# A change to a kernel

A Trainium2 kernel in Tile. Each change is traced through the code before it is run; then its result is given, and at the end why.

## The inputs

From the reference program:

~~~python
D_MODEL = 1024
BATCH = 1
SEQ = 1024
DEPTH = 1
N_MIXERS = 2
N_HGRN_LAYERS = (DEPTH + N_MIXERS - 1) // N_MIXERS
N_ATTN_LAYERS = (DEPTH - 1 + N_MIXERS - 1) // N_MIXERS
HGRN_HEAD_DIM = 128
HGRN_HEADS = D_MODEL // HGRN_HEAD_DIM
HGRN_CHUNK = 64
ATTN_HEADS = 16
ATTN_HEAD_DIM = D_MODEL // ATTN_HEADS
DILATED_GROUPS = ((128, 1), (512, 4), (2048, 16))
N_GROUPS = len(DILATED_GROUPS)
ATTN_BLOCK = 128
MLP_HIDDEN = 4 * D_MODEL
NORM_EPS = 1e-6
MIX_WIDTH = D_MODEL
CONV_WIDTH = MIX_WIDTH // 2
CONV_GROUPS = 8
CONV_K = 3
RET_WIDTH = MIX_WIDTH - CONV_WIDTH
RET_HEADS = 4
RET_HEAD_DIM = RET_WIDTH // RET_HEADS
RET_CHUNK = 128
ROPE_BASE = 10000.0
D_FF = 4 * D_MODEL
IN_COLS = 3 * CONV_WIDTH + 4 * RET_WIDTH
_drawn_inputs = setup_inputs
def setup_inputs(seed=0):
    out = dict(first_inputs(seed))
    for name, value in second_inputs(seed + 1).items():
        if name != "x":
            out[name + "_2"] = value
    return out
def setup_inputs(seed=0):
    import zlib
    import numpy as np
    out = dict(_drawn_inputs(seed))
    spreads = {}
    factors = {'hgrn_out_norm': 3.254, 'ret_norm_g_2': 3.215, 'norm_mlp': 2.721, 'conv_norm_g_2': 2.883}
    for name, (base, spread) in spreads.items():
        noise = np.random.default_rng([zlib.crc32(name.encode()), seed]).standard_normal(out[name].shape)
        drawn = base * np.exp(spread * noise) if base else spread * noise
        out[name] = __import__('jax').numpy.asarray(drawn.astype(out[name].dtype))
    for name, factor in factors.items():
        out[name] = (out[name] * factor).astype(out[name].dtype)
    return out
~~~

## The kernel

This version passes the check below. Parts that the changes do not touch are left out, as marked.

~~~python
from collections import defaultdict, deque
from contextlib import ExitStack
import numpy as np
import concourse.bacc as bacc
import concourse.bass as bass
import concourse.tile as tile
from concourse import mybir
from concourse.bass_utils import run_bass_kernel_spmd
F32 = mybir.dt.float32
F32R = mybir.dt.float32r
I32 = mybir.dt.int32
U8 = mybir.dt.uint8
AF = mybir.ActivationFunctionType
ALU = mybir.AluOpType
MUL, ADD, SUB, MAX = ALU.mult, ALU.add, ALU.subtract, ALU.max
AX = mybir.AxisListType
P = 128
T = 1024
D = 1024
KT = 8
HALF = 512
NCH = 8
EPS = 1e-6
HEAD_SCALE = float(np.float32(128.0) ** np.float32(-0.5))
N_SLOTS = 50
N_TMP = 8
N_LOOK = 2
N_SLABS = 204
FIRST_MLP, SECOND_MLP = 40, 140
# ... lines 30 to 37 stand in the diff
W2_FIRST_AT = (0, 0, 2, 2, 4, 4)
W2_AT = (5, 7, 9, 13, 12, 11)
LOAD_W_AT = (4, 3)
EIGHTH0_AT = (5, 12, 7, 15, 10, 17, 12, 15, 11, 17, 14, 18, 14, 18)
# ... lines 42 to 45 left out
COMBINE_AT = (13, 18, 23, 23)
INPUT_BY = "GGVV"
W1_FIRST_BY = "GGVV"
W1_BY = "VGVV"
# ... lines 50 to 63 stand in the diff
        self.ready = deque(range(n))
        self.where = {}
        self.count = 0
    def get(self, name, dt=F32, shape=(P, T)):
        if not self.ready:
            raise RuntimeError(f"no slot is left for {name}")
        i = self.ready.popleft()
        self.count += 1
        t = self.pool.tile(list(shape), dt, tag=f"s{i}", name=f"{name}_{self.count}")
        self.where[id(t)] = (i, t, name)
        return t
    def put(self, *tiles):
        for t in tiles:
            self.ready.append(self.where.pop(id(t))[0])
class Kernel:
    def __init__(self, tc, ctx, x, w, consts, masks, tab, out):
        self.tc, self.nc = tc, tc.nc
        self.low = self.nc.vector
        self.x_dram, self.w_dram, self.c_dram = x, w, consts
        self.m_dram, self.tab_dram, self.out_dram = masks, tab, out
        cp = ctx.enter_context(tc.tile_pool(name="consts", bufs=1))
        self.cp = cp
        self.sm = ctx.enter_context(tc.tile_pool(name="small", bufs=2))
        self.tp = ctx.enter_context(tc.tile_pool(name="tmp", bufs=N_TMP))
        self.slots = Slots(ctx.enter_context(tc.tile_pool(name="slots", bufs=1)), N_SLOTS)
# ... lines 89 to 94 left out
        self.split = {}
        self.next_load = 0
        self.next_split = 0
        self.next_use = 0
        self.look = N_LOOK
        self.limit = FIRST_MLP
        self.dram = ctx.enter_context(tc.tile_pool(name="dram", bufs=1, space=bass.MemoryType.DRAM))
    def by(self, letters):
        return [{"G": self.nc.gpsimd, "V": self.nc.vector}[c] for c in letters]
    def nm(self, s):
        self.n += 1
        return f"{s}{self.n}"
    def tmp(self, shape=(P, HALF), dt=F32):
        return self.tp.tile(list(shape), dt, tag="tmp", name=self.nm("tmp"))
    def bank(self, shape=(P, HALF)):
        return self.ps2.tile(list(shape), F32, tag="ps2", name=self.nm("ps"))
    def accb(self):
        return self.acc.tile([P, HALF], F32, tag="acc", name=self.nm("acc"))
    def col(self, i, n=1):
        return self.cs[:, i:i + n]
    def at(self, delay, fn):
        self.plan[self.slot + delay].append(fn)
    def tick(self):
        while self.slot in self.plan:
            for fn in self.plan.pop(self.slot):
                fn()
        self.slot += 1
# ... lines 122 to 130 left out
    def load_to(self, n):
        while self.next_load < n:
            self.load_next()
# ... lines 134 to 136 left out
        st = self.stage.pop(i)
        hi, lo = self.split[i] = (self.slots.get("hi", F32R), self.slots.get("lo", F32R))
        self.nc.scalar.copy(hi, st)
        self.low.tensor_tensor(lo, st, hi.bitcast(F32), op=SUB)
        self.slots.put(st)
    def split_of(self, src):
        hi = self.slots.get("hi", F32R)
        lo = self.slots.get("lo", F32R)
        self.nc.scalar.copy(hi, src)
        self.low.tensor_tensor(lo, src, hi.bitcast(F32), op=SUB)
        return hi, lo
    def use(self, n=1):
        i = self.next_use
        self.next_use += n
        while self.next_split < min(i + n, self.limit):
            self.split_next()
        for _ in range(self.next_split, min(i + max(n, self.look + 1), self.limit)):
            self.at(1, self.split_next)
        while self.next_load < min(i + max(n, self.look + 1) + 2, self.limit + 2):
            self.load_next()
        return [self.split.pop(j) for j in range(i, i + n)]
    def done(self, ws):
        for hi, lo in ws:
            self.slots.put(hi, lo)
    def mm3(self, ps, ah, al, bh, bl, start, stop):
        mm = self.nc.tensor.matmul
        mm(ps, lhsT=ah, rhs=bh, start=start, stop=False)
        mm(ps, lhsT=ah, rhs=bl, start=False, stop=False)
        mm(ps, lhsT=al, rhs=bh, start=False, stop=stop)
    def unit(self, w, src, half):
        hi, lo = w
        ps = self.accb()
        tk = slice(half * HALF, (half + 1) * HALF)
        for k in range(KT):
            xh, xl = src[k]
            c = slice(k * P, (k + 1) * P)
            self.mm3(ps, hi[:, c], lo[:, c], xh[:, tk], xl[:, tk], k == 0, k == KT - 1)
            if k == 3:
                self.tick()
        self.tick()
        return ps
    def unit_b(self, ws, src, pair, ps=None):
        if ps is None:
            ps = self.accb()
        for j in range(2):
            self.col_b(ws, src, 2 * pair + j, range(KT), ps[:, j * 256:(j + 1) * 256])
            self.tick()
        return ps
    def col_b(self, ws, src, t, ks, ps, ends=(0, KT - 1)):
        for k in ks:
            hi, lo = ws[k // 4]
            xh, xl = src[k]
            c = slice((k % 4) * 256, (k % 4 + 1) * 256)
            tk = slice(t * P, (t + 1) * P)
            self.mm3(ps, xh[:, tk], xl[:, tk], hi[:, c], lo[:, c], k == ends[0], k == ends[1])
    def rsqrt(self, ss, n, scale, square=False, engine=None):
        ve = engine or self.nc.vector
        ms = self.sm.tile([P, n], F32, tag=f"ms{n}", name=self.nm("ms"))
        z = self.sm.tile([P, n], F32, tag=f"z{n}", name=self.nm("z"), bufs=4)
        t = self.sm.tile([P, n], F32, tag=f"t{n}", name=self.nm("t"))
        dv = self.nc.vector
        dv.tensor_scalar(ms, ss, scale, EPS, op0=MUL, op1=ADD)
        dv.tensor_scalar(z.bitcast(I32), ms.bitcast(I32), -0.5, 1597463007.0, op0=MUL, op1=ADD)
        for _ in range(3):
# ... lines 201 to 211 left out
    def square_in(self, xt, j, half, sqs, gain=1.0, engine=None, late=False):
        tk = slice(half * HALF, (half + 1) * HALF)
# ... lines 214 to 221 left out
    def split_x(self, xt, gain, u, half, late=False):
        tk = slice(half * HALF, (half + 1) * HALF)
        uh, ul = u
# ... lines 225 to 228 left out
    def stats(self, sqs, chunks, ps=None):
# ... lines 230 to 242 left out
        ps = self.bank()
        self.nc.tensor.matmul(ps[:, :n * P], lhsT=self.cs[:, C_ONES:C_ONES + P], rhs=b[:, :n * P], start=True, stop=True)
        return ps
    def norm_rows(self, sqs, half, rb, square=False, delay=2, then=None):
        ps = self.stats(sqs, range(4 * half, 4 * half + 4))
        z = self.rsqrt(ps[:, 4 * half:4 * half + 4], 4, 1.0 / D, square)
        b = self.spread(z, 4)
        def fin():
            pr = self.turn(b)
            self.nc.scalar.copy(rb[:, half * HALF:(half + 1) * HALF], pr)
            if then is not None:
                then()
# ... lines 255 to 257 left out
        nc, S = self.nc, self.slots
# ... lines 259 to 261 left out
        ac = self.ac[:, h % 2 * 256:(h % 2 + 1) * 256]
        st = {"off": 0}
# ... lines 264 to 402 left out
        for i, fn in enumerate((diag, level0, level1, level2)):
# ... lines 404 to 406 left out
        for i, fn in enumerate((krt, states, outs, scale, final)):
# ... lines 408 to 436 left out
    def outputs(self, a3, v, qx, s):
        nc = self.nc
        banks = []
# ... lines 440 to 450 left out
    def head_norm(self, banks):
        nc = self.nc
        ss = self.sm.tile([P, 8], F32, tag="ss8", name=self.nm("ss"))
        for g, ps in enumerate(banks):
            sq = self.tmp()
# ... lines 456 to 458 left out
    def scaled_heads(self, banks, z):
        nc = self.nc
        os_ = self.slots.get("os")
        for g, ps in enumerate(banks):
            for c in range(4):
                i = 4 * g + c
                nc.scalar.activation(os_[:, i * P:(i + 1) * P], ps[:, c * P:(c + 1) * P], AF.Copy,
                                     scale=z[:, i:i + 1])
        return os_
    def turn_heads(self, os_, on, gain):
        for g in range(2):
            ps = self.bank()
            for c in range(4):
                t = slice((4 * g + c) * P, (4 * g + c + 1) * P)
                self.nc.tensor.transpose(ps[:, c * P:(c + 1) * P], os_[:, t], self.ident)
            self.nc.scalar.activation(on[:, g * HALF:(g + 1) * HALF], ps, AF.Copy, scale=gain)
    def times_rb(self, ps, half):
        z = self.tmp()
# ... lines 477 to 485 stand in the diff
            nc.vector.tensor_tensor(z, sg, on()[:, tk], op=MUL)
            nc.scalar.copy(yh[:, tk], z)
        def low():
            nc.vector.tensor_tensor(yl[:, tk], z, yh[:, tk].bitcast(F32), op=SUB)
            if done is not None:
                done()
        self.at(GATE_AT[0], product)
        self.at(GATE_AT[1], low)
    def values(self, ps, pair, vs, zs):
        for j in range(2):
            self.values1(ps[:, j * 256:(j + 1) * 256], 2 * pair + j, vs, zs[pair // 2])
    def values1(self, ps, c, vs, z):
        for i in range(2):
            self.nc.scalar.activation(vs[i][:, c * P:(c + 1) * P], ps[:, i * P:(i + 1) * P],
                                      AF.Copy, scale=z[:, c % 4:c % 4 + 1])
    def run(self):
        nc, S = self.nc, self.slots
# ... lines 503 to 530 left out
        self.masks = self.cp.tile([P, M_N], U8, name="masks")
# ... lines 532 to 535 left out
        sm = self.cp
        lbx = self.col(C_LB, 8)
        e = sm.tile([P, 8], F32, name="lb_e")
        d = sm.tile([P, 8], F32, name="lb_d")
        self.lb = sm.tile([P, 8], F32, name="lb")
        self.omlb = sm.tile([P, 8], F32, name="omlb")
        self.c1 = sm.tile([P, 8], F32, name="c1")
# ... lines 543 to 549 stand in the diff
        self.on = [None] * 8
        zs = [None, None]
        vs = [S.get("v"), S.get("v")]
        ws = [(S.get("hi", F32R), S.get("lo", F32R)) for _ in range(2)]
        banks = [self.accb() for _ in range(4)]
        def split_w(k, n):
            hi, lo = ws[k // 4]
            c = slice((k % 4) * 256, (k % 4) * 256 + n)
            nc.scalar.copy(hi[:, c], wst[k // 4][:, c])
# ... lines 559 to 573 left out
        self.next_split = self.next_use = 2
# ... lines 575 to 577 left out
        for k in range(KT):
            self.square_in(x[k], k, 0, sqs)
        bp = [self.bank() for _ in range(2)]
        self.unit_b(ws, u, 2, bp[0])
        self.col_b(ws, u, 6, range(KT), bp[1][:, :256])
        zs[0] = self.norm_rows(sqs, 0, self.rb, delay=0)
        for k in range(KT):
            self.square_in(x[k], k, 1, sqs, engine=nc.vector)
        for t in range(4):
# ... lines 587 to 593 stand in the diff
                copy(self.masks[:, i * 384:(i + 1) * 384].rearrange("p (v c x) -> p v c x", v=6, x=8),
                     mf[:, i * 48:(i + 1) * 48].rearrange("p (v x) -> p v x", x=8)[:, :, None]
                     .to_broadcast([P, 6, NCH, 8]))
            copy(self.masks[:, M_16:M_DIAG].rearrange("p (c t) -> p c t", t=16),
# ... lines 598 to 608 stand in the diff
            for p in range(2):
                self.values(bp[p], 2 + p, vs, zs)
            S.put(*x, sqs)
        self.at(2, second_half)
        self.done(ws)
        for h in range(8):
            if h % 2 == 0 and h:
                vs = [S.get("v"), S.get("v")]
                ws = self.use(2)
# ... lines 618 to 642 left out
            self.done(ws)
        y = []
        for j in range(8):
            ws = self.use()
            for half in range(2):
                ps = self.unit(ws[0], u, half)
                if half == 0:
                    y.append((S.get("yh", F32R), S.get("yl", F32R)))
                self.gate(ps, half, lambda j=j: self.on[j], *y[j],
# ... lines 652 to 661 stand in the diff
        sp, us, rb = self.mixer2(x, u, st)
        self.mlp(sp, us, rb, False)
    PARTS = {"P1": ("A11", "B11"), "P2": ("A12", "B21"), "P3": ("S4", "B22"), "P4": ("A22", "T4"),
             "P5": ("S1", "T1"), "P6": ("S2", "T2"), "P7": ("S3", "T3")}
    def hilo(self, dst_hi, dst_lo, src):
        self.nc.scalar.copy(dst_hi, src)
        self.nc.vector.tensor_tensor(dst_lo, src, dst_hi.bitcast(F32), op=SUB)
    def expand(self, st, names, engines):
        S = self.slots
# ... lines 671 to 673 left out
        def blocks(key, pair, tiles):
# ... lines 675 to 686 left out
        if names == "A":
            def full():
                two("k_full", st["1"], ("A11", "A12"))
            def sums_f():
# ... lines 691 to 693 left out
            def sums_g():
# ... lines 695 to 700 left out
            def split_g():
                two("k_g", st["g"], ("S3", "S4"))
                S.put(st["g"])
# ... lines 704 to 719 left out
            def split_g():
                two("k_g", st["g"], ("T3", "T4"))
                S.put(st["g"])
# ... lines 723 to 730 left out
    def expand_at(self, s, offsets, before=None):
        left = [4]
        def step(n):
            if n == "full" and before is not None:
                before()
            s[n]()
            if n not in ("split_f", "split_g"):
                left[0] -= 1
                if not left[0]:
                    s["drop"]()
        for n, o in zip(self.STEPS, offsets):
            self.at(o, lambda n=n: step(n))
    def prep_w(self, i, offsets, by):
        st = {}
        def before():
            st["1"], st["2"] = self.stage.pop(i), self.stage.pop(i + 1)
        self.expand_at(self.expand(st, "A", self.by(by)), offsets, before)
        return st
    ORDER = ("P1", "P2", "P3", "P5", "P6", "P7", "P4")
    W_FREE = {"P2": ("k_full",), "P6": ("k_f",), "P7": ("k_g",), "P4": ("k_one",)}
    B_FREE = {"P1": ("k_one",), "P3": ("k_full",), "P6": ("k_f",), "P4": ("k_g",)}
    def group(self, w, bs, c0, out, free, second=("P2", "P5", "P7")):
        for name in self.ORDER:
            an, bn = self.PARTS[name]
            ps = self.bank() if name in second else self.accb()
            ah, al = w[an]
            for k, b in enumerate(bs):
                c = slice(c0 + k * P, c0 + (k + 1) * P)
                bh, bl = b[bn]
# ... lines 760 to 766 left out
    def project(self, y, x, gain, first):
        nc, S = self.nc, self.slots
        xs = [None] * KT
        sqs = S.get("sqs")
        sp = [self.dram.tile([P, T], F32, name=self.nm("xs"), tag=f"xs{j}") for j in range(KT)]
        us = [{} for _ in range(4)]
        n = 0
        v, p = nc.vector, nc.gpsimd
        base = (SECOND_MLP, FIRST_MLP)[first]
        self.look = 1
        A, B = slice(0, HALF), slice(HALF, T)
        def scaled(j, st, name, tk=slice(0, T)):
            if name not in st:
                st[name] = S.get("us")
            nc.scalar.activation(st[name][:, tk], xs[j][:, tk], AF.Copy, scale=self.col(gain + j))
            if tk.stop == T:
                nc.sync.dma_start(sp[j], xs[j])
# ... lines 784 to 796 stand in the diff
                        break
                    v.tensor_tensor(xs[j][:, tk], ps, xs[j][:, tk], op=ADD)
                    self.square_in(xs[j], n, half, sqs)
                    if kp == 3:
                        if j == 3 and half == 1:
                            self.at(0, lambda: scaled(3, us[3], "1"))
                        elif j == 7:
                            self.at(0, lambda: scaled(7, us[3], "2", A))
# ... lines 805 to 818 left out
        st = us[3]
# ... lines 820 to 824 left out
        hi, lo = st["k_full"] = (S.get("hi", F32R), S.get("lo", F32R))
# ... lines 826 to 833 left out
        sq = self.tmp()
# ... lines 835 to 842 left out
        rb = S.get("rb")
        self.rb_ready = False
        part = []
# ... lines 846 to 852 left out
            def fin():
                for h in range(2):
                    nc.scalar.copy(rb[:, h * HALF:(h + 1) * HALF], self.turn(b[h]))
                self.rb_ready = True
# ... lines 857 to 864 left out
    def mlp(self, sp, us, rb, first):
        nc, S = self.nc, self.slots
        v, p = nc.vector, nc.gpsimd
        base = (SECOND_MLP, FIRST_MLP)[first]
        dram = lambda name, n: [self.dram.tile([P, T], F32, name=self.nm(name), tag=f"{name}{j}") for j in range(n)]
# ... lines 870 to 877 left out
        w_next = self.w0
# ... lines 879 to 913 left out
        def hidden(i):
# ... lines 915 to 919 left out
            def done(r, h):
                if last:
                    save(hid[2 * (i - 14) + r], h, st[r][:, h * HALF:(h + 1) * HALF])
                    if (r, h) in ((0, 1), (1, 0)):
                        self.at(HIDDEN_AT[2], lambda: S.put(st.pop(r)))
                elif (r, h) == (0, 0):
                    save(parts["one"][i // 2], i % 2, st[0][:, A])
                elif (r, h) == (1, 1):
                    self.at(HIDDEN_AT[0], first)
                elif (r, h) == (1, 0):
                    self.at(HIDDEN_AT[1], second)
            def save(to, c, src):
                to = [t[:, c * HALF:(c + 1) * HALF] for t in to]
                if len(to) == 1:
                    nc.sync.dma_start(to[0], src)
                    return
                hi, lo = self.tmp(dt=F32R), self.tmp(dt=F32R)
                nc.scalar.copy(hi, src)
                def low():
                    v.tensor_tensor(lo, src, hi.bitcast(F32), op=SUB)
                    nc.sync.dma_start(to[0], hi.bitcast(F32))
                    nc.sync.dma_start(to[1], lo.bitcast(F32))
                self.at(HIDDEN_AT[2], low)
# ... lines 943 to 960 left out
            def emit(r, h, ps, other):
                tk = slice(h * HALF, (h + 1) * HALF)
                if r not in st:
                    st[r] = S.get("hq")
                t = st[r][:, tk]
                v.tensor_tensor(t, ps, other, op=ADD)
                def finish():
                    v.scalar_tensor_tensor(t, t, 0.0, rb[:, tk], op0=MAX, op1=MUL)
                    nc.scalar.activation(t, t, AF.Square)
                    done(r, h)
                waiting.append(finish)
                while self.rb_ready and waiting:
                    waiting.pop(0)()
# ... lines 974 to 983 left out
                    v.tensor_tensor(u2, ps, st["p1"], op=ADD)
                    t = self.tmp()
                    v.tensor_tensor(t, st["P5"], u2, op=ADD)
# ... lines 987 to 989 left out
                    v.tensor_tensor(u3, ps, st["u2"], op=ADD)
# ... lines 991 to 1016 left out
            def out(name, ps):
                if name in own and e == 0:
                    nc.scalar.copy(own[name], ps)
                else:
                    t = own.get(name, res.get(name))
                    v.tensor_tensor(t, ps, t, op=ADD)
# ... lines 1023 to 1065 left out
        S = self.slots
        v, p = self.nc.vector, self.nc.gpsimd
        a, b = accs[g]
        A, B = slice(0, HALF), slice(HALF, T)
        p1, u2, u3, p5 = a[:, A], a[:, B], b[:, A], b[:, B]
# ... lines 1071 to 1083 left out
        hi, lo = tail["ws"][2 * (g // 2) + j // 4]
        ps = self.accb()[:, :n]
# ... lines 1086 to 1093 left out
        nc, S = self.nc, self.slots
        sqs, sqg = S.get("sqs"), S.get("sqg")
        un = [None] * KT
        self.limit = SECOND_MLP
        self.look = N_LOOK
        self.next_split = self.next_use = nxt
# ... lines 1100 to 1128 left out
    def mlp_last(self, x, combine, tail):
        nc, S = self.nc, self.slots
# ... lines 1131 to 1133 left out
        for t0, n in ((0, 512), (512, 256), (768, 256)):
# ... lines 1135 to 1143 left out
            def stat(t0=t0, m=m, st=st):
# ... lines 1145 to 1153 left out
            for i, j in enumerate((0, 4, 1, 5, 2, 6, 3, 7)):
# ... lines 1155 to 1160 left out
                else:
                    sq = st["sq"] = self.tmp((P, n))
                    nc.scalar.activation(sq, x[j][:, tk], AF.Square)
                    if i < 7:
                        nc.gpsimd.tensor_tensor(sqs[:, tk], sqs[:, tk], sq, op=ADD)
            self.at(1, stat)
            self.at(3, turn)
            for j in range(8):
                self.at(4 + j // 2, lambda j=j, store=store: store(j))
# ... lines 1170 to 1186 stand in the diff
                nc.vector.tensor_tensor(t[:, tk], t[:, tk], rb[:, tk], op=MUL)
        def norms():
            z1 = self.rsqrt(ps1[:, :NCH], NCH, 1.0 / D)
            ps = self.stats(sqs[1], range(NCH), self.accb())
            m = self.sm.tile([P, NCH], F32, tag="m", name=self.nm("m"))
            nc.vector.tensor_tensor(m, z1, z1, op=MUL)
            nc.vector.tensor_tensor(m, m, ps[:, :NCH], op=MUL)
            z = self.rsqrt(m, NCH, 1.0 / D)
            nc.vector.tensor_tensor(z, z, z1, op=MUL)
            S.put(*sqs)
            for half in range(2):
                c = slice(4 * half, 4 * half + 4)
                zs[half] = z[:, c]
                b[half] = (self.spread(z[:, c], 4), self.spread(z1[:, c], 4))
        def fin(half):
            tk = slice(half * HALF, (half + 1) * HALF)
            nc.scalar.copy(rb[:, tk], self.turn(b[half][0]))
            nc.scalar.copy(rx[:, tk], self.turn(b[half][1]))
            rotate(half)
            if half == 1:
# ... lines 1207 to 1245 stand in the diff
                    sw = self.tmp()
                    nc.scalar.copy(sw[:64], ps[64:])
                    nc.scalar.copy(sw[64:], ps[:64])
                    nc.vector.tensor_tensor(dst[:, tk], ps, cos[:, tk], op=MUL)
# ... lines 1250 to 1340 stand in the diff
        cd = float(np.float32(gamma ** 128))
        def scores():
            a = st["a"] = S.get("a")
            dm = dx[:, h * P:(h + 1) * P]
            for g in range(2):
                ps = self.bank()
# ... lines 1347 to 1365 left out
        def outs():
            o = self.outputs(st["a"].rearrange("p (c t) -> p c t", t=P), v, q, st["s"])
            S.put(v, q, st["s"], st["a"])
            st["z"] = self.head_norm(o)
# ... lines 1370 to 1378 stand in the diff
    f32 = np.float32
    s = np.arange(P)
    w = s[:, None] % 32
    t = np.arange(32)
    masks = np.zeros((P, 144), f32)
    for i, b in enumerate(B4):
        for v, (src, dst) in enumerate(((0, 1), (1, 2), (2, 3), (0, 2), (1, 3), (0, 3))):
            to = t[t // b % 4 == dst]
            masks[:, i * 48 + v * 8:i * 48 + (v + 1) * 8] = (w // (4 * b) == to // (4 * b)) & (w // b % 4 == src)
    masks[:, 96:112] = w < 16
    masks[:, 112:] = w == t
    half = 64
# ... lines 1391 to 1397 stand in the diff
    idx = np.arange(P, dtype=np.float64)
    zeta = np.zeros((P, 4), f32)
    for h in range(4):
        diff = idx[None, :] - idx[:, None]
# ... lines 1402 to 1411 stand in the diff
    return w.reshape(2, 4, P, -1, 256).transpose(3, 0, 2, 1, 4).reshape(-1, P, 1024)
def kernel(**inputs):
    a = {k: np.asarray(v) for k, v in inputs.items()}
    f32 = np.float32
    wi = a["hgrn_w_in"][0]
    sq, sf, sg = slabs(wi[:, :1024]), slabs(wi[:, 1024:2048]), slabs(wi[:, 3072:])
    sv = slabs2(wi[:, 2048:3072])
    w = []
    for p in range(4):
        w += [sv[2 * p], sv[2 * p + 1], sf[2 * p], sq[2 * p], sf[2 * p + 1], sq[2 * p + 1]]
    pairs = [0, 4, 1, 5, 2, 6, 3, 7]
    w += list(sg) + [slabs(a["hgrn_w_out"][0])[j] for j in pairs]
    def mlp(w1, w2):
        w2 = w2.reshape(8, 2, 2, P, 2, 2, 2, P)
        return list(slabs(w1)) + list(w2[[*EIGHTHS, 7]].transpose(0, 5, 4, 3, 2, 6, 1, 7).reshape(32, P, 1024))
    w += mlp(a["mlp_w1"][0], a["mlp_w2"][0])
# ... lines 1428 to 1449 stand in the diff
    arrays, args = {}, []
    for name, v in (("x", xt), ("w", w), ("consts", consts), ("masks", masks), ("tab", tab)):
        v = np.ascontiguousarray(v)
        arrays[f"in_{name}"] = v
        args.append(nc.dram_tensor(f"in_{name}", v.shape, mybir.dt.from_np(v.dtype), kind="ExternalInput").ap())
    args.append(nc.dram_tensor("out_y", (KT, P, T), F32, kind="ExternalOutput").ap())
# ... lines 1456 to 1462 left out
~~~

## The check

Each version is built for the chip and then run in the instruction-level simulator with its race detector on. The run must end, and the outputs must be finite and agree with the reference within bounds. A version can fail by a data race, a semaphore race, a deadlock, NaN or inf, wrong values, a read of memory that it has not written, or a refusal by the build. The simulator fills memory that was never written with NaN and refuses most reads of bytes that still belong to an earlier tile. Tile gives a tile its slot at its first write; tiles of one tag take their slots in the order in which the code first writes them, while other ready work may be reordered; a deadlock over slots is found when the kernel is built. The race detector takes semaphore waits and drains, with what follows from them, as order. Queue order serves between TensorE's matmuls and transposes, except in the row-tile case below; on another engine it does not order a compute instruction's write after an earlier compute instruction's read, whatever the distance. It also counts as data races, when nothing orders them, two engines on one PSUM bank and 32-partition quadrant, reads included; two matmuls from different row tiles of one tiling mode into one bank and quadrant; and two Pool instructions in which different Q7 cores both read or both write the same 16 partitions, the cores being counted from each operand's start partition. A wait on an engine's compute instruction covers its earlier compute instructions. Most reads of SBUF or PSUM bytes last written under another tensor's name are refused, padding included.

## Change 1, to the kernel above

~~~diff
--- before.py
+++ after.py
@@ -30,8 +30,14 @@
 MLP_SLABS = 64
 SCAN_AT = (0, 0, 2, 5, 7, 8, 10, 12, 15, 16, 21, 24)
 RETENTION_AT = (2, 4, 5, 5, 13, 14)
-CONV_NORM_AT = (2, 4, 5)
-CONV_SPLIT_AT = (55, 56, 59, 59)
+BLOCKS_AT = (1, 3, 5, 6)
+T2_AT = (2, 2, 3, 3)
+G_AT = (1, 1, 2, 2)
+CONV_W0_AT = (0, 1, 2, 2, 2, 3)
+CONV_W_AT = (3, 4, 5, 5, 5, 6)
+NORM_AT = (0, 4, 5, 6, 7, 9)
+CONV_SPLIT_AT = (1, 2, 12, 13)
+LATE_SPLIT_AT = (3, 4)
 GATE_AT = (0, 1)
 INPUT_AT = (0, 0, 1, 4, 1, 3)
 W1_AT = (0, 3, 4, 4, 4, 4)
@@ -50,14 +56,16 @@
 W2_FIRST_BY = "GGVV"
 W2_BY = "GVGG"
 HIDDEN_BY = "GVVV"
+BLOCKS_BY = "GVGV"
+CONV_BY = "GGGG"
 EIGHTHS = (3, 0, 1, 2, 4, 5, 6)
 STORED_SPLIT = ("one",)
 B4 = (1, 4)
 M_16, M_DIAG, M_N = 768, 896, 1152
 C_IDENT, C_ONES = 0, 128
 C_NMIX, C_NMLP, C_NFIN, C_LB, C_ONORM, C_N1, C_N2, C_FIN = (256 + 8 * i for i in range(8))
-C_CW, C_CG, C_RG, C_ZETA, C_BLK = 320, 332, 336, 340, 344
-C_N = 346
+C_CW, C_CG, C_RG, C_ZETA = 320, 332, 336, 340
+C_N = 344
 class Slots:
     def __init__(self, pool, n):
         self.pool = pool
@@ -477,9 +485,10 @@
         self.nc.vector.tensor_tensor(z, ps, self.rb[:, half * HALF:(half + 1) * HALF], op=MUL)
         return z
     def gate(self, ps, half, on, yh, yl, done=None):
+        self.gated(self.times_rb(ps, half), half, on, yh, yl, done)
+    def gated(self, z, half, on, yh, yl, done=None):
         nc = self.nc
         tk = slice(half * HALF, (half + 1) * HALF)
-        z = self.times_rb(ps, half)
         sg = self.tmp()
         nc.scalar.activation(sg, z, AF.Silu)
         def product():
@@ -543,7 +552,7 @@
         nc.vector.tensor_tensor(d, lbx, lbx, op=SUB)
         nc.scalar.activation(e, d, AF.Exp)
         self.a_bufs = [S.get("a") for _ in range(2)]
-        self.ac = S.get("ac")
+        self.ac = sm.tile([P, HALF], F32, name="ac")
         u = [(S.get("uh", F32R), S.get("ul", F32R)) for _ in range(KT)]
         sqs = S.get("sqs")
         self.rb = S.get("rb")
@@ -587,7 +596,6 @@
             self.values1(banks[t], t, vs, zs[0])
         self.col_b(ws, u, 7, range(KT), bp[1][:, 256:])
         self.tick()
-        self.blocks = sm.tile([P, P], F32R, name="blocks")
         def set_masks():
             copy = nc.scalar.copy
             for i in range(2):
@@ -598,11 +606,9 @@
                  mf[:, None, 96:112].to_broadcast([P, NCH, 16]))
             copy(self.masks[:, M_DIAG:].rearrange("p (c t) -> p c t", t=32),
                  mf[:, None, 112:144].to_broadcast([P, NCH, 32]))
-            copy(self.blocks.rearrange("p (g f) -> p g f", g=2),
-                 self.col(C_BLK, 2)[:, :, None].to_broadcast([P, 2, 64]))
             S.put(mf)
         self.at(2, set_masks)
-        for a in (*self.a_bufs, self.ac[:, :512]):
+        for a in (*self.a_bufs, self.ac):
             nc.gpsimd.memset(a, 0.0)
         def second_half():
             zs[1] = self.norm_rows(sqs, 1, self.rb, delay=1)
@@ -652,10 +658,10 @@
                           done=(lambda j=j: S.put(self.on[j])) if half else None)
             self.done(ws)
         self.drain()
-        S.put(*self.a_bufs, self.ac, self.rb)
+        S.put(*self.a_bufs, self.rb)
         for a in u:
             S.put(*a)
-        sp, us, rb = self.project(y, None, C_NMLP, True)
+        sp, us, rb = self.project(y, self.x_dram, C_NMLP, True)
         self.gg = sm.tile([P, 8], F32, name="gg")
         nc.vector.tensor_tensor(self.gg, self.col(C_NFIN, 8), self.col(C_N1, 8), op=MUL)
         x, u, st = self.mlp(sp, us, rb, True)
@@ -784,13 +790,10 @@
                 S.put(xs[j])
         for kp in range(4):
             for j in (kp, kp + 4):
-                if x is None:
-                    xs[j] = S.get("x")
-                    nc.sync.dma_start(xs[j], self.x_dram[j])
-                else:
-                    xs[j] = x[j]
+                xs[j] = S.get("x")
+                nc.sync.dma_start(xs[j], x[j])
                 ws = self.use()
-                for half in range(2):
+                for half in ((1, 0) if n == 0 and not first else (0, 1)):
                     tk = (A, B)[half]
                     ps = self.unit(ws[0], y, half)
                     if j == 7 and half == 1:
@@ -1170,17 +1173,17 @@
         self.drain()
     def mixer2(self, x, u, sqs):
         nc, S = self.nc, self.slots
+        v, p = nc.vector, nc.gpsimd
+        A, B = slice(0, HALF), slice(HALF, T)
         self.rb = rb = S.get("rb")
-        rx = S.get("rx")
-        cos, sin, dx = S.get("cos"), S.get("sin"), S.get("dx")
+        dram = lambda name, n: [self.dram.tile([P, T], F32, name=self.nm(name), tag=f"{name}{j}") for j in range(n)]
+        on_dram, xn_dram, f_dram, g_dram = dram("on", 4), dram("xn", KT), dram("tf", 4), dram("tg", 4)
+        nxt = self.next_use
+        pairs = nxt + 12
         zs = [None, None]
         b = [None, None]
         y = [None] * 8
         on = self.on = [None] * 4
-        def tables():
-            for i, t in enumerate((cos, sin, dx)):
-                nc.sync.dma_start(t, self.tab_dram[i])
-        self.at(0, tables)
         def rotate(half):
             tk = slice(half * HALF, (half + 1) * HALF)
             for t in (cos, sin):
@@ -1207,39 +1210,94 @@
                 for j in range(KT):
                     self.at(2 + j, lambda j=j: normed(j))
         def normed(j):
-            nc.vector.scalar_tensor_tensor(x[j], x[j], self.col(C_NFIN + j), rx, op0=MUL, op1=MUL)
+            v.scalar_tensor_tensor(x[j], x[j], self.col(C_NFIN + j), rx, op0=MUL, op1=MUL)
+            nc.sync.dma_start(xn_dram[j], x[j])
+            S.put(x[j])
             if j == KT - 1:
                 S.put(rx)
-        vs = [S.get("v") for _ in range(4)]
-        self.look = 3
-        ws = self.use(2)
+        def block_sums(kp):
+            st = {"1": S.get("us"), "2": S.get("us")}
+            for n, j in (("1", kp), ("2", kp + 4)):
+                nc.scalar.activation(st[n], x[j], AF.Copy, scale=self.gg[:, j:j + 1])
+            e = self.expand(st, "B", self.by(BLOCKS_BY))
+            e["sums_f"]()
+            e["sums_g"]()
+            def save():
+                nc.sync.dma_start(f_dram[kp], st["f"])
+                nc.sync.dma_start(g_dram[kp], st["g"])
+                S.put(st["1"], st["2"], st["f"], st["g"])
+            self.at(1, save)
+        for kp in range(4):
+            self.at(BLOCKS_AT[kp], lambda kp=kp: block_sums(kp))
+        self.look = 1
+        self.limit = pairs
+        ws = [None] * 4
         banks = [self.bank() for _ in range(4)]
         order = (0, 4, 1, 5, 2, 6, 3, 7)
-        for k in order:
+        def values_k(t, k, ps):
+            hi, lo = ws[k % 4]
+            c = slice(k // 4 * HALF, (k // 4 + 1) * HALF)
+            tk = slice(t * P, (t + 1) * P)
+            uh, ul = u[k]
+            self.mm3(ps, uh[:, tk], ul[:, tk], hi[:, c], lo[:, c], k == order[0], k == order[-1])
+        def values_out(t, ps):
+            for i in range(4):
+                nc.scalar.activation(vs[i][:, t * P:(t + 1) * P], ps[:, i * P:(i + 1) * P], AF.Copy,
+                                     scale=zs[t // 4][:, t % 4:t % 4 + 1])
+        for n, k in enumerate(order):
+            if n % 2 == 0:
+                ws[k] = self.use()[0]
             for t in range(4):
-                self.col_b(ws, u, t, (k,), banks[t][:, :256], (order[0], order[-1]))
-            if k >= 4:
-                self.tick()
+                values_k(t, k, banks[t])
+            self.tick()
         ps1 = self.stats(sqs[0], range(NCH), self.accb())
         self.at(0, norms)
-        bp = [self.unit_b(ws, u, 2)]
-        for t in range(4):
-            self.values1(banks[t], t, vs[:2], zs[0])
-        self.at(0, lambda: fin(0))
-        bp.append(self.unit_b(ws, u, 3))
-        for p in range(2):
-            self.values(bp[p], 2 + p, vs[:2], zs)
+        vs = [S.get("v") for _ in range(4)]
+        rx, cos, sin, dx = S.get("rx"), S.get("cos"), S.get("sin"), S.get("dx")
+        for i, t in enumerate((cos, sin, dx)):
+            nc.sync.dma_start(t, self.tab_dram[i])
+        for t in range(4, NCH):
+            ps = self.accb()
+            for n, k in enumerate(order):
+                values_k(t, k, ps)
+                if n == 3:
+                    self.tick()
+            self.tick()
+            if t == 4:
+                for i in range(4):
+                    values_out(i, banks[i])
+                self.at(0, lambda: fin(0))
+                self.at(1, lambda: fin(1))
+            values_out(t, ps)
         self.done(ws)
-        self.at(0, lambda: fin(1))
-        ws = self.use(2)
         self.look = N_LOOK
-        for p in range(4):
-            self.values(self.unit_b(ws, u, p), p, vs[2:], zs)
-        self.done(ws)
+        us = [{} for _ in range(4)]
+        todo = [{} for _ in range(4)]
+        def load_blocks(kp, name):
+            t = todo[kp][name] = S.get(name)
+            nc.sync.dma_start(t, (f_dram if name == "f" else g_dram)[kp])
+        def split_t2(kp):
+            t2 = us[kp]["t2"] = S.get("t2", F32R)
+            self.hilo(t2[:, A], t2[:, B], todo[kp]["f"][:, B])
+        def split_t1(kp):
+            f = todo[kp].pop("f")
+            self.hilo(u[kp][0][:, B], u[kp][1][:, B], f[:, A])
+            S.put(f)
+        def split_g(kp):
+            g = todo[kp].pop("g")
+            gh, gl = us[kp]["k_g"] = (S.get("hi", F32R), S.get("lo", F32R))
+            self.hilo(gh, gl, g)
+            S.put(g)
+            us[kp].update(T3=(gh[:, A], gl[:, A]), T4=(gh[:, B], gl[:, B]))
         for h in range(4):
             q, k = S.get("q"), S.get("k")
             for dst in (q, k):
                 ws = self.use()
+                if h == 3 and dst is k:
+                    w_next = self.prep_w(pairs, CONV_W0_AT, CONV_BY)
+                    for kp in range(4):
+                        self.at(kp, lambda kp=kp: load_blocks(kp, "f"))
+                        self.at(T2_AT[kp], lambda kp=kp: split_t2(kp))
                 for half in range(2):
                     tk = slice(half * HALF, (half + 1) * HALF)
                     ps = self.unit(ws[0], u, half)
@@ -1250,91 +1308,197 @@
                     nc.vector.tensor_tensor(sw, sw, sin[:, tk], op=MUL)
                     nc.vector.tensor_tensor(dst[:, tk], dst[:, tk], sw, op=ADD)
                     if dst is k and half == 1:
-                        self.retention(h, q, k, vs[h], dx)
+                        self.retention(h, q, k, vs[h], dx, on_dram[h])
                 self.done(ws)
         S.put(cos, sin)
+        for kp in range(4):
+            split_t1(kp)
+            self.at(G_AT[kp], lambda kp=kp: load_blocks(kp, "g"))
+            self.at(G_AT[kp] + 2, lambda kp=kp: split_g(kp))
+        rb2 = S.get("rb2")
+        sel, raw = S.get("sel", F32R), S.get("raw")
+        nc.sync.dma_start(raw, self.tab_dram[3])
+        def round_sel():
+            nc.scalar.copy(sel, raw)
+            S.put(raw)
+        self.at(2, round_sel)
+        self.at(6, lambda: p.tensor_tensor(rb2, rb, rb, op=MUL))
+        for kp in range(4):
+            (ah, al), (bh, bl), t2 = u[kp], u[kp + 4], us[kp]["t2"]
+            us[kp].update(B11=(ah[:, A], al[:, A]), B21=(bh[:, A], bl[:, A]), B22=(bh[:, B], bl[:, B]),
+                          T1=(ah[:, B], al[:, B]), T2=(t2[:, A], t2[:, B]),
+                          k_one=(), k_full=(bh, bl), k_f=(ah, al, t2))
+        yc = [None] * 4
+        n_pair = [0]
+        def pair(out, last=False):
+            nonlocal w_next
+            i = n_pair[0] = n_pair[0] + 1
+            w = w_next
+            if i < 8:
+                w_next = self.prep_w(pairs + 2 * i, CONV_W_AT, CONV_BY)
+            self.load_to(pairs + 2 * i + 2)
+            free = [([w], self.W_FREE)]
+            if last:
+                free.append((us, self.B_FREE))
+            self.group(w, us, 0, self.four(out), free)
+        def product(i):
+            cc, ch = S.get("cc"), S.get("ch")
+            def out(r, half, ps, other):
+                tk = (A, B)[half]
+                v.tensor_tensor((cc, ch)[r][:, tk], ps, other, op=ADD)
+                if r:
+                    v.tensor_tensor(cc[:, tk], cc[:, tk], ch[:, tk], op=MUL)
+                    p.tensor_tensor(cc[:, tk], cc[:, tk], rb2[:, tk], op=MUL)
+                if (r, half) == (1, 0):
+                    S.put(ch)
+                    self.at(1, conv)
+            def conv():
+                t = yc[i] = S.get("yc")
+                w = lambda j: self.col(C_CW + 4 * j + i)
+                nc.scalar.activation(t, cc, AF.Copy, scale=w(2))
+                v.scalar_tensor_tensor(t[:, 1:], cc[:, :-1], w(1), t[:, 1:], op0=MUL, op1=ADD)
+                v.scalar_tensor_tensor(t[:, 2:], cc[:, :-2], w(0), t[:, 2:], op0=MUL, op1=ADD)
+                S.put(cc)
+                self.at(1, lambda: p.tensor_tensor(t, t, rb, op=MUL))
+            return out
+        def gated(i):
+            def out(r, half, ps, other):
+                tk = (A, B)[half]
+                t = self.tmp()
+                v.tensor_tensor(t, ps, other, op=ADD)
+                v.tensor_tensor(yc[i + r][:, tk], yc[i + r][:, tk], t, op=MUL)
+                if (r, half) == (1, 0):
+                    self.conv_norm(i, yc, sel, y)
+            return out
         def split_y(j):
             t = y[j]
             hi, lo = y[j] = (S.get("hi", F32R), S.get("lo", F32R))
             nc.scalar.copy(hi, t)
-            nc.gpsimd.tensor_tensor(lo, t, hi.bitcast(F32), op=SUB)
+            p.tensor_tensor(lo, t, hi.bitcast(F32), op=SUB)
             S.put(t)
-        for i in range(4):
-            if i == 0:
-                for n in range(4):
-                    self.at(CONV_SPLIT_AT[n], lambda n=n: split_y(n))
-            cc, yc = S.get("cc"), S.get("yc")
-            for part in range(3):
-                ws = self.use()
-                for half in range(2):
-                    tk = slice(half * HALF, (half + 1) * HALF)
-                    ps = self.unit(ws[0], u, half)
-                    if part == 0:
-                        nc.vector.tensor_tensor(cc[:, tk], ps, rb[:, tk], op=MUL)
-                    elif part == 1:
-                        z = self.times_rb(ps, half)
-                        nc.vector.tensor_tensor(cc[:, tk], cc[:, tk], z, op=MUL)
-                        if half == 1:
-                            w = lambda j: self.col(C_CW + 4 * j + i)
-                            nc.scalar.activation(yc, cc, AF.Copy, scale=w(2))
-                            nc.vector.scalar_tensor_tensor(yc[:, 1:], cc[:, :-1], w(1), yc[:, 1:], op0=MUL, op1=ADD)
-                            nc.vector.scalar_tensor_tensor(yc[:, 2:], cc[:, :-2], w(0), yc[:, 2:], op0=MUL, op1=ADD)
-                            S.put(cc)
-                    else:
-                        z = self.times_rb(ps, half)
-                        nc.vector.tensor_tensor(yc[:, tk], yc[:, tk], z, op=MUL)
-                        self.conv_norm(i, yc, half, y)
-                self.done(ws)
-        self.low = nc.gpsimd
-        for j in range(4):
-            ws = self.use()
-            for half in range(2):
-                ps = self.unit(ws[0], u, half)
-                if half == 0:
-                    y[4 + j] = (S.get("yh", F32R), S.get("yl", F32R))
-                self.gate(ps, half, lambda j=j: on[j], *y[4 + j],
-                          done=(lambda j=j: S.put(on[j])) if half else None)
-            self.done(ws)
+        def gates(j):
+            def load(r):
+                on[j + r] = S.get("on")
+                nc.sync.dma_start(on[j + r], on_dram[j + r])
+            for r in range(2):
+                self.at(0, lambda r=r: load(r))
+            def out(r, half, ps, other):
+                i = 4 + j + r
+                tk = (A, B)[half]
+                z = self.tmp()
+                v.tensor_tensor(z, ps, other, op=ADD)
+                v.tensor_tensor(z, z, rb[:, tk], op=MUL)
+                if j == 0:
+                    y[i] = on[i - 4]
+                    nc.scalar.activation(z, z, AF.Silu)
+                    self.at(0, lambda: v.tensor_tensor(y[i][:, tk], z, y[i][:, tk], op=MUL))
+                    return
+                if y[i] is None:
+                    y[i] = (S.get("yh", F32R), S.get("yl", F32R))
+                self.gated(z, half, lambda: on[j + r], *y[i],
+                           done=(lambda: S.put(on[j + r])) if half != r else None)
+            return out
+        for i in (0, 2):
+            pair(product(i))
+            pair(product(i + 1))
+            if i:
+                S.put(rb2)
+            pair(gated(i))
+        self.low = p
+        for n in range(4):
+            self.at(CONV_SPLIT_AT[n], lambda n=n: split_y(n))
+        pair(gates(0))
+        self.next_split = self.next_use = pairs + 16
+        self.limit = SECOND_MLP
+        self.at(6, self.split_next)
+        for n in range(2):
+            self.at(LATE_SPLIT_AT[n], lambda n=n: split_y(4 + n))
+        pair(gates(2), True)
         self.drain()
-        S.put(rb)
-        for a in u:
-            S.put(*a)
+        S.put(rb, sel)
         self.low = nc.vector
-        return self.project(y, x, C_N2, False)
-    def conv_norm(self, i, yc, half, y):
+        return self.project(y, xn_dram, C_N2, False)
+    def four(self, emit):
+        nc, st = self.nc, {}
+        v = nc.vector
+        def out(name, ps):
+            if name == "P1":
+                st["p1"] = self.tmp()
+                nc.scalar.copy(st["p1"], ps)
+            elif name in ("P2", "P3", "P5"):
+                st[name] = ps
+                if name == "P2":
+                    emit(0, 0, ps, st["p1"])
+            elif name == "P6":
+                u2 = st["u2"] = self.tmp()
+                v.tensor_tensor(u2, ps, st["p1"], op=ADD)
+                t = self.tmp()
+                v.tensor_tensor(t, st["P5"], u2, op=ADD)
+                emit(0, 1, st["P3"], t)
+            elif name == "P7":
+                u3 = st["u3"] = self.tmp()
+                v.tensor_tensor(u3, ps, st["u2"], op=ADD)
+                emit(1, 1, st["P5"], u3)
+            else:
+                emit(1, 0, ps, st["u3"])
+        return out
+    def conv_norm(self, i, yc, sel, y):
         nc, S = self.nc, self.slots
-        tk = slice(half * HALF, (half + 1) * HALF)
+        v, p = nc.vector, nc.gpsimd
         A, B = slice(0, HALF), slice(HALF, T)
-        n1, n2, n3 = S.get("n1"), S.get("n2", F32R), S.get("n3")
-        sq, ms, hi, lo, z, t = n1[:, A], n1[:, B], n2[:, A], n2[:, B], n3[:, A], n3[:, B]
-        dv = nc.vector
-        nc.scalar.activation(sq, yc[:, tk], AF.Square)
-        nc.scalar.copy(hi, sq)
-        nc.gpsimd.tensor_tensor(lo, sq, hi.bitcast(F32), op=SUB)
+        st = {}
+        blocks = [(r, h) for r in range(2) for h in range(2)]
+        of = lambda n, k: sel[:, k * HALF + n * P:k * HALF + (n + 1) * P]
+        def squares(n):
+            r, h = blocks[n]
+            t = st[n] = S.get("n", F32R)
+            sq = self.tmp()
+            nc.scalar.activation(sq, yc[i + r][:, (A, B)[h]], AF.Square)
+            nc.scalar.copy(t[:, A], sq)
+            p.tensor_tensor(t[:, B], sq, t[:, A].bitcast(F32), op=SUB)
+        def total(n):
+            if n == 0:
+                st["ps"] = self.bank()
+            t = st.pop(n)
+            for c in (A, B):
+                nc.tensor.matmul(st["ps"], lhsT=of(n, 0), rhs=t[:, c], start=(n, c) == (0, A), stop=(n, c) == (3, B))
+            S.put(t)
         def stat():
+            ps = st["ps"]
+            m = st["m"] = S.get("m")
+            n = st["n"] = S.get("z")
+            ms, z, t = m[:, A], n[:, A], n[:, B]
+            v.tensor_scalar(ms, ps, 1.0 / 64, EPS, op0=MUL, op1=ADD)
+            v.tensor_scalar(z.bitcast(I32), ms.bitcast(I32), -0.5, 1597463007.0, op0=MUL, op1=ADD)
+        def step():
+            ms, z, t = st["m"][:, A], st["n"][:, A], st["n"][:, B]
+            v.tensor_tensor(t, z, z, op=MUL)
+            v.scalar_tensor_tensor(t, t, -0.5, ms, op0=MUL, op1=MUL)
+            v.scalar_tensor_tensor(z, t, 1.5, z, op0=ADD, op1=MUL)
+        def split():
+            step()
+            t = st["s"] = S.get("n", F32R)
+            self.hilo(t[:, A], t[:, B], st["n"][:, A])
+            S.put(st.pop("m"), st.pop("n"))
+        def fin(n):
+            r, h = blocks[n]
             ps = self.bank()
-            nc.tensor.matmul(ps, lhsT=self.blocks, rhs=hi, start=True, stop=False)
-            nc.tensor.matmul(ps, lhsT=self.blocks, rhs=lo, start=False, stop=True)
-            dv.tensor_scalar(ms, ps, 1.0 / 64, EPS, op0=MUL, op1=ADD)
-            dv.tensor_scalar(z.bitcast(I32), ms.bitcast(I32), -0.5, 1597463007.0, op0=MUL, op1=ADD)
-            nc.vector.tensor_tensor(t, z, z, op=MUL)
-            nc.vector.tensor_tensor(t, t, ms, op=MUL)
-            nc.vector.tensor_scalar(t, t, -0.5, 1.5, op0=MUL, op1=ADD)
-            nc.vector.tensor_tensor(z, t, z, op=MUL)
-        def step():
-            dv.tensor_tensor(t, z, z, op=MUL)
-            dv.scalar_tensor_tensor(t, t, -0.5, ms, op0=MUL, op1=MUL)
-            dv.scalar_tensor_tensor(z, t, 1.5, z, op0=ADD, op1=MUL)
-        def fin():
-            step()
-            S.put(n2)
-            dv.scalar_tensor_tensor(yc[:, tk], z, self.col(C_CG + i), yc[:, tk], op0=MUL, op1=MUL)
-            S.put(n1, n3)
-            y[i] = yc
-        self.at(CONV_NORM_AT[0], stat)
-        self.at(CONV_NORM_AT[1], step)
-        self.at(CONV_NORM_AT[2], fin)
-    def retention(self, h, q, k, v, dx):
+            for c in (A, B):
+                nc.tensor.matmul(ps, lhsT=of(n, 1), rhs=st["s"][:, c], start=c == A, stop=c == B)
+            o = yc[i + r][:, (A, B)[h]]
+            v.scalar_tensor_tensor(o, ps, self.col(C_CG + i + r), o, op0=MUL, op1=MUL)
+            if n == 3:
+                S.put(st.pop("s"))
+                for r in range(2):
+                    y[i + r] = yc[i + r]
+        for n in range(4):
+            self.at(NORM_AT[0] + n, lambda n=n: squares(n))
+            self.at(NORM_AT[0] + n + 1, lambda n=n: total(n))
+        for at, fn in zip(NORM_AT[1:5], (stat, step, step, split)):
+            self.at(at, fn)
+        for n in range(4):
+            self.at(NORM_AT[5] + n, lambda n=n: fin(n))
+    def retention(self, h, q, k, v, dx, to):
         nc, S = self.nc, self.slots
         st = {}
         gamma = 1.0 - 2.0 ** (-5.0 - h)
@@ -1370,9 +1534,10 @@
         def scale():
             st["os"] = self.scaled_heads(*st["z"])
         def final():
-            on = self.on[h] = S.get("on")
+            on = S.get("on")
             self.turn_heads(st["os"], on, self.col(C_RG + h))
-            S.put(st["os"])
+            nc.sync.dma_start(to, on)
+            S.put(st["os"], on)
         for f, t in zip((scores, kt, states, outs, scale, final), RETENTION_AT):
             self.at(t, f)
 def shape_tables():
@@ -1391,7 +1556,7 @@
     inv = (f32(1.0) / (f32(10000.0) ** (np.arange(half, dtype=f32) / f32(half)))).astype(f32)
     ang = np.arange(T, dtype=f32)[None, :] * inv[:, None]
     cos, sin = np.cos(ang).astype(f32), np.sin(ang).astype(f32)
-    tab = np.zeros((3, P, T), f32)
+    tab = np.zeros((4, P, T), f32)
     tab[0] = np.concatenate([cos, cos])
     tab[1] = np.concatenate([-sin, sin])
     lg = np.log(1.0 - 2.0 ** (-5.0 - np.arange(4)))
@@ -1402,10 +1567,11 @@
         tab[2, :, h * P:(h + 1) * P] = np.where(diff >= 0, np.exp(lg[h] * np.maximum(diff, 0)), 0.0) * HEAD_SCALE
         tab[2, :, 512 + h * P:512 + (h + 1) * P] = np.exp(lg[h] * (idx + 1.0))[None]
         zeta[:, h] = np.exp(lg[h] * (127 - idx)) * HEAD_SCALE
-    blk = np.zeros((P, 2), f32)
-    blk[:64, 0] = 1.0
-    blk[64:, 1] = 1.0
-    return masks, tab, zeta, blk
+    rows, group = np.arange(P) // 16, (np.arange(P) >= 64).astype(int)
+    for n in range(4):
+        tab[3, :, n * P:(n + 1) * P] = rows[None, :] == 2 * n + group[:, None]
+        tab[3, :, 512 + n * P:512 + (n + 1) * P] = np.arange(P)[:, None] == 16 * (2 * n + group[None, :])
+    return masks, tab, zeta
 def slabs(w):
     return w.reshape(8, P, -1, P).transpose(2, 1, 0, 3).reshape(-1, P, 1024)
 def slabs2(w):
@@ -1428,22 +1594,22 @@
     z = a["w_in_2"]
     cb, cc, ch = (slabs(z[:, 512 * i:512 * (i + 1)]) for i in range(3))
     rq, rk, rg = (slabs(z[:, 1536 + 512 * i:1536 + 512 * (i + 1)]) for i in (0, 1, 3))
-    w += list(slabs2(z[:, 2560:3072]))
+    w += list(z[:, 2560:3072].reshape(2, 4, P, 512).transpose(1, 2, 0, 3).reshape(4, P, 1024))
     for h in range(4):
         w += [rq[h], rk[h]]
-    for i in range(4):
-        w += [cc[i], ch[i], cb[i]]
+    for i in (0, 2):
+        w += [cc[i], ch[i], cc[i + 1], ch[i + 1], cb[i], cb[i + 1]]
     w += list(rg) + [slabs(a["w_out_2"])[j] for j in pairs]
     w += mlp(a["w_up_2"], a["w_down_2"])
     w = np.stack(w)
     assert w.shape[0] == N_SLABS
-    masks, tab, zeta, blk = shape_tables()
+    masks, tab, zeta = shape_tables()
     cols = lambda v: np.asarray(v).reshape(-1, P).T
     consts = np.concatenate([
         np.eye(P, dtype=f32), np.ones((P, P), f32),
         cols(a["norm_mix"]), cols(a["norm_mlp"]), cols(a["norm_final"]), cols(a["hgrn_lower_bound"]),
         cols(a["hgrn_out_norm"]), cols(a["norm1_g_2"]), cols(a["norm2_g_2"]), cols(a["final_norm_g_2"]),
-        cols(a["conv_w_2"]), cols(a["conv_norm_g_2"]), cols(a["ret_norm_g_2"]), zeta, blk], axis=1)
+        cols(a["conv_w_2"]), cols(a["conv_norm_g_2"]), cols(a["ret_norm_g_2"]), zeta], axis=1)
     assert consts.shape == (P, C_N)
     xt = np.ascontiguousarray(a["x"][0].T).reshape(KT, P, T)
     nc = bacc.Bacc("TRN2", target_bir_lowering=False, num_devices=1, dynamic_dma_scratch_size=1024)
~~~

### Trace

1. The hunks in order.
- Timing constants: `BLOCKS_AT`, `T2_AT`, `G_AT`, `CONV_W0_AT`, `CONV_W_AT`, `NORM_AT`, `CONV_SPLIT_AT`, `LATE_SPLIT_AT`. `C_BLK` goes and `C_N` becomes 344.
- `gate` is split into `gate` and `gated`.
- `ac` moves from a slot to a 2 KiB constant tile, and `blocks` (512 B) goes.
- `project` reloads x from DRAM. The half order becomes (1, 0) for the first column of the second call.
- `mixer2`: DRAM tiles `on`, `xn`, `tf`, `tg`; block sums; a new value projection; `pair`, `product`, `gated`, `gates`; new slots `rb2`, `sel`, `raw`, `t2`.
- `four` and a new `conv_norm`; `retention` stores `on` to DRAM.
- Host: `tab` gets a fourth plane, and the slabs are reordered.

2. Slab numbers. The first mixer has 24 + 8 + 8 = 40 slabs and its MLP 64, so the second mixer starts at 104. Its 4 values, 8 q/k, 12 conv, 4 gates and 8 outputs make 36, and 104 + 36 = 140 = `SECOND_MLP`. With `nxt` = 104, `pairs` = 116. Eight `pair` calls take 116 to 131, and `pairs + 16` = 132 is the first output slab. Order `cc[i], ch[i], cc[i + 1], ch[i + 1], cb[i], cb[i + 1]` matches product, product, gated. This agrees.

3. Value projection. The slab reshape puts row block k = 4a + n at slab n, columns 512a. The code reads `ws[k % 4]` at `k // 4 * HALF`. At n = 0 slab 0 is taken; at n = 1, k = 4 uses the same slab; at n = 6 slab 3 is taken and n = 7 ends with k = 7. Each bank starts at k = 0 and stops at k = 7. `norms` runs in the tick at t = 4, n = 3, before `values_out(i, banks[i])` reads `zs[0]`. Closed.

4. x. Is `x[j]` put back before `block_sums` reads it? The block sums run at ticks 1, 3, 5, 6. `fin(1)` is only scheduled at t = 4, after eight ticks of the value loop, and `normed` follows by 2 + j. `S.put(x[j])` comes after the DMA into `xn_dram`, and `project` loads `xn_dram` much later. Closed.

5. f blocks. During the last k projection, four ticks run. `load_blocks` is at 0, 1, 2, 3 and `split_t2` at 2, 2, 3, 3. At 3, load 3 is appended before its split. Two `unit` calls tick four times, so `split_t1` after the loop finds `todo[kp]["f"]`. It overwrites the B half of `u[kp]` after the last direct projection. `k_f=(ah, al, t2)` is released at P6, after P1, P5 and P6 used those tiles. Closed.

6. The tick rate of `group`. Lines 760 to 766 are left out, so the rate must be inferred. `unit` ticks once per four `mm3` calls, and a product of `group` over four `bs` has four. The seven missing lines have room for the `mm3` call, `out`, nested release loops and one tick. Offsets agree with seven ticks a group: `CONV_W_AT` ends at 6, the seventh tick; `CONV_SPLIT_AT` ends at 13, the last tick of two groups; `self.at(6, self.split_next)` is the last tick of the last pair. One tick a product is thus the likely reading, but it is an inference.

7. g blocks at that rate. `split_g` runs at 3, 3, 4, 4. Five products (P1, P2, P3, P5, P6) precede P7, so ticks 0 to 4 have run when P7 looks up `T3`. Closed, with no tick to spare.

8. `rb2`. Its only write is `self.at(6, lambda: p.tensor_tensor(rb2, rb, rb, op=MUL))`, scheduled just before `pair(product(0))`. No tick lies between, because `prep_w` and `load_to` only schedule and load. The first read is in `product`: `p.tensor_tensor(cc[:, tk], cc[:, tk], rb2[:, tk], op=MUL)` under `if r:`. In `four`, P7 calls `emit(1, 1, ...)` and P4 calls `emit(1, 0, ...)`.

Who writes `rb2` before that read? With one tick a product, P7 is the sixth: five ticks have run if `out` precedes the tick, six if it follows. Offset 6 needs the seventh. Either way P7's `out` emits the read of `rb2[:, B]` before the write has been emitted. P4's read of the A half comes first too if `out` precedes the tick. Tile derives dependencies from the order in which code is traced, so the later write becomes a write after a read, not a producer. The slot then holds no bytes of `rb2`.

Only two or more ticks a product would save it: P7 would then come after at least ten.

9. Conv norm. The squares run at 0 to 3, totals at 1 to 4. `stat` at 4 is appended after `total(3)`. `fin(3)` at 12 sets `y[i + r]`, and `split_y(2)` at 12, appended later, follows it. `sel` is rounded at 2, long before. The one-hot sums put each 16-row block into its own row group, and the second half of `tab[3]` spreads it back over 64 partitions. Closed.

10. Gates. `load` at 0 fills `on` before P2's emit. For j = 0 the product is queued at 0 and `split_y(4 + n)` follows at 3 and 4 of the next pair. For j = 2, `half != r` is true at (0, 1) and (1, 0), the last emits of each r, so each `on` is put back once. The order is right. `on_dram[3]` is stored at tick 14 of its retention and read many groups later.

11. Space. `ac` adds 2048 B, while `blocks` and two constant columns free 520 B: a growth of 1528 B per partition. The 50 slots of 4 KiB and eight temporaries of 2 KiB take 221184 B. With 224 KiB less 1 KiB scratch (228352 B), 7168 B remain. Visible constants (1376 + 1152 + 2048) and small tiles leave some room, but lines left out prevent a full total. Live slots cannot be totalled either. The new Pool operands are all in SBUF, which suits the Trainium skill's rule that GpSimd cannot reach PSUM.

12. Weighing. The layouts, DRAM round trips and releases hold. The fault found is `rb2`: written at offset 6 and read by P7's emit of the first pair, before the seventh tick. It depends on the inferred tick rate but on no schedule. The forecast is a read of a tile that has not been written.

Verdict before the run: it reads memory that it has not written, or goes out of bounds (chance of passing: 30 in 100).

### Result

The version read memory that it had not written, or went out of bounds.

~~~text
RuntimeError: Attempt to read data for sbuf tensor rb2_1015_12478 (id: 1371) accessed memory that's potentially conflicting with
  - v_950_11363 (line 80, 
~~~

## Trying a fix

Step 8 of the trace found this fault. The message names `rb2_1015_12478`: its read in `product` is emitted before its only write at offset 6, so its slot's bytes still belong to `v_950_11363`. The text is cut after "line 80", the line that creates slot tiles. `rb` is complete, so writing `rb2` at its `S.get` relies on no tick count.

~~~diff
--- before.py
+++ after.py
@@ -1323,5 +1323,5 @@
             S.put(raw)
         self.at(2, round_sel)
-        self.at(6, lambda: p.tensor_tensor(rb2, rb, rb, op=MUL))
+        p.tensor_tensor(rb2, rb, rb, op=MUL)
         for kp in range(4):
             (ah, al), (bh, bl), t2 = u[kp], u[kp + 4], us[kp]["t2"]
~~~

Both halves of `rb2` are now written before the first `pair` is traced, so every later read depends on that write, at any tick rate. `rb` is final by then, and the slot, PSUM and byte counts do not change. The write may wait in the Pool queue for the slot's last reader, which is already traced. The main risk is a second fault in the convolution, gate or output code that the stopped run never reached. Chance of passing: 82 in 100.

The patched version passed the check.

The run confirms that the early write is enough for the check; the patched version was not run on a chip. It cures the fault: `rb2` is filled before any reader is traced, and no wait beyond that dependency is added. It gives up the change's delay of this Pool write behind the first products. A small offset such as 2 in the same `self.at` should do too, but it would rest on how many ticks come before `P7`.

## Why change 1 failed

Tile takes dependencies from the order in which code is traced, so a write queued behind its readers becomes a write after a read and supplies nothing to them. Before the change these lines used no tile of squared scales: the code, with `times_rb` for the second factor, multiplied each product by `rb`, which was written long before.

A chip would be harmed. It has no such check, and by the code the B half of `cc` would be multiplied by leftover data instead of the squared row scale, giving wrong values (not run).

The trace in hindsight. The forecast was right, by the right cause. Step 8 decided it. It rested on step 6, which inferred one tick a product from left-out lines. The failure fits that reading: fewer than seven ticks ran before `P7` of the first pair. The patched version was traced to the end, so `split_g` at offset 4 had filled `T3` before that `P7` looked it up: at least five ticks had run. The two runs thus bear out five or six ticks before `P7`, though the line with the tick is not printed. Step 9 misstates the sums: the first half of `tab[3]` adds up each group of 64 partitions into its own 16-row block, and it does not take 16-row blocks as input; its order of writes and reads holds. Recounted: 104 + 36 = 140, 116 + 16 = 132, and 228352 - 221184 = 7168 hold. Step 11's total and step 7's "no tick to spare" stayed open on left-out lines; the pass of the patched version, which leaves these places as they were, settles that they do not fail the check.

To carry over. When a change delays a tile's only write by a tick offset, count the ticks that actually run before the first traced read, and require the write to be traced before that read: in an earlier tick, or earlier among the calls of the same tick.
